# A change to a kernel

A Trainium2 kernel in raw Bass. Each change is traced through the code before it is run; then its result is given, and at the end why.

## The inputs

From the reference program:

~~~python
D_MODEL = 1024
BATCH = 1
SEQ = 512
DEPTH = 2
N_Q_HEADS = 8
N_KV_HEADS = 2
HEAD_DIM = 64
Q_GROUP = N_Q_HEADS // N_KV_HEADS
WINDOW = 128
BLOCK = 128
ROPE_THETA = 500000.0
ROT_DIM = HEAD_DIM // 4
ATTN_WIDTH = N_Q_HEADS * HEAD_DIM
KV_WIDTH = N_KV_HEADS * HEAD_DIM
NEG_INF = -1e30
CONV_WIDTH = D_MODEL // 2
CONV_K = 3
SSM_WIDTH = D_MODEL // 2
SSM_GROUP = 16
SSM_GROUPS = SSM_WIDTH // SSM_GROUP
SSM_STATE = 64
DT_MIN = 1e-3
DT_MAX = 1e-1
N_BRANCH = 3
GATE_WIDTH = N_BRANCH * D_MODEL
FFN_HIDDEN = -(-8 * D_MODEL // (3 * 256)) * 256
NORM_EPS = 1e-6
IN_SIZES = (ATTN_WIDTH, KV_WIDTH, KV_WIDTH, CONV_WIDTH, CONV_WIDTH, CONV_WIDTH, SSM_WIDTH, GATE_WIDTH)
IN_COLS = sum(IN_SIZES)
IN_SPLITS = tuple(int(v) for v in np.cumsum(IN_SIZES)[:-1])
DEPTH_2 = 1
V_DIM = 2 * HEAD_DIM
N_HEADS = D_MODEL // V_DIM
D_QK = 2 * N_HEADS * HEAD_DIM
D_V = N_HEADS * V_DIM
D_CONV = D_MODEL
CONV_WIDTH_2 = 31
D_FF = 4 * D_MODEL
N_BRANCH_2 = 2
N_MOD = 6
Q_BLOCK = 128
def setup_inputs(seed=0):
    out = dict(first_inputs(seed))
    for name, value in second_inputs(seed + 1).items():
        if name != "x":
            out[name + "_2"] = value
    return out
def setup_inputs(seed=0):
    import zlib
    import numpy as np
    out = dict(_drawn_inputs(seed))
    spreads = {}
    factors = {'ssm_a_re': 200.0,
     'lambda_q2_2': 8.0,
     'lambda_k2_2': 8.0,
     'b_gate': 4.754,
     'attn_sinks': 3.469,
     'ssm_a_im': 40.224,
     'ssm_b_re': 55.024,
     'ssm_b_im': 55.296,
     'ssm_c_re': 56.288,
     'ssm_c_im': 55.144,
     'ssm_log_dt': 44.096}
    for name, (base, spread) in spreads.items():
        noise = np.random.default_rng([zlib.crc32(name.encode()), seed]).standard_normal(out[name].shape)
        drawn = base * np.exp(spread * noise) if base else spread * noise
        out[name] = __import__('jax').numpy.asarray(drawn.astype(out[name].dtype))
    for name, factor in factors.items():
        out[name] = (out[name] * factor).astype(out[name].dtype)
    return out
~~~

## The kernel

This version passes the check below. Parts that the changes do not touch are left out, as marked.

~~~python
import concourse.bass as bass
from concourse import mybir
from contextlib import ExitStack, contextmanager
import itertools
import math
F32 = mybir.dt.float32
F32R = mybir.dt.float32r
ALU = mybir.AluOpType
ACT = mybir.ActivationFunctionType
AX = mybir.AxisListType
P = 128
T = 512
NB = T // P
D = 1024
KD = D // P
DEPTH = 2
# ... lines 17 to 24 left out
SSM_TILES = 4
STEP = 4
NC = T // STEP
# ... lines 28 to 36 left out
IN_U, IN_K, IN_V, IN_Q, IN_CB, IN_CC, IN_CX, IN_G = 2304, 512, 640, 0, 768, 1280, 1792, 2816
# ... lines 38 to 65 left out
    def __init__(self, eng, sem, reached=0):
        self.eng, self.sem, self.base, self.k = eng, sem, 0, reached
    def done(self, ins):
        ins.then_inc(self.sem, 1)
        self.k += 1
        self.eng.wait_ge(self.sem, self.base + self.k)
# ... lines 72 to 82 left out
def build(nc, d):
    with ExitStack() as top:
        stage = [""]
        def sb(stack, name, shape, dt=F32):
            return stack.enter_context(nc.sbuf_tensor("sb_" + stage[0] + name, shape, dt))
        all_sems = []
        def sem(name):
            s = top.enter_context(nc.semaphore(name))
            all_sems.append(s)
            return s
# ... lines 93 to 96 left out
        ident = sb(top, "ident", [P, P])
        band = sb(top, "band", [P, 2 * P])
        ones = sb(top, "ones", [P, 2])
# ... lines 100 to 106 left out
        (a_hi, a_hi_32), (a_lo, a_lo_32), (b_hi, b_hi_32), (b_lo, b_lo_32), (c_pair, c_pair_32) = (
            both_kinds(n) for n in ("a_hi", "a_lo", "b_hi", "b_lo", "c_pair"))
# ... lines 109 to 111 left out
        norm_gains = sb(top, "norm_gains", [P, 2, KD])
        ps = top.enter_context(nc.psum_tensor("ps", [P, 8, T], F32))
# ... lines 114 to 117 left out
        powers = sb(first_block, "powers", [P, 2, STEP - 1, DEPTH, 16])
# ... lines 119 to 133 left out
        scaled = sem("scaled")
        next_hi = sem("next_hi")
        next_square = sem("next_square")
# ... lines 137 to 143 left out
        spread = sem("spread")
# ... lines 145 to 150 stand in the diff
                assert nums == list(range(nums[0], nums[-1] + 1))
                nc.sync.sem_clear(range(nums[0], nums[-1] + 1))
        before = [0]
        def place(u, turn0):
            return (before[0] + u) % SLOTS, turn0 + (before[0] + u) // SLOTS
        def load_unit(sp, u, src, turn0=0):
# ... lines 157 to 163 left out
        def round_unit(act, u, turn0=0):
# ... lines 165 to 168 left out
            act.activation(w_hi[:, s, :], raw[:, s, :], ACT.Copy).then_inc(hi_done[s], 1)
# ... lines 170 to 176 left out
        def multiply_unit(pe, u, outs, rhs, first, last, turn0=0, only=None, ready=None, between=None,
# ... lines 178 to 182 left out
            for o, out in enumerate(outs):
# ... lines 184 to 187 left out
                for i, (hi, lo) in enumerate(rhs):
                    if ready is not None and o == 0:
                        ready(i)
                    at = i * n + o * P
# ... lines 192 to 205 left out
        def dve_add_squares(dve, steps, sq, before=0, turn=0):
# ... lines 207 to 238 left out
        def dve_rest(dve, steps, tiles, gain, h_hi, h_lo, sq, total=0):
# ... lines 240 to 252 left out
        LAM = [(powers[:, 0, i, :, :], powers[:, 1, i, :, :]) for i in range(STEP - 1)]
# ... lines 254 to 268 left out
        def act_keep_row(act, row):
            act.wait_ge(spread, 1)
            act.activation(row, ps[:, SPREAD_BANK, :], ACT.Copy).then_inc(row_kept, 1)
        def act_normed(act, tiles, src, h_hi):
            for kt in tiles:
                act.wait_ge(normed, kt + 1)
                act.activation(h_hi[:, kt, :], src[:, kt, :], ACT.Copy).then_inc(h_hi_done, 1)
# ... lines 276 to 284 left out
        SUM_BANK, SPREAD_BANK = 7, 6
# ... lines 286 to 310 left out
        at1 = {g: i for i, g in enumerate(G1)}
        KV_AT = at1[("kv", 0)]
        ATT_AT = at1[("co", 3)]
# ... lines 314 to 319 stand in the diff
        ANGLES_AT = {2: 0, 5: 1, 7: 2, 10: 3}
# ... lines 321 to 327 stand in the diff
        c_powers = sem("c_powers")
# ... lines 329 to 335 stand in the diff
        ssm_y_free = sem("ssm_y_free")
# ... lines 337 to 362 left out
        first_spread = sem("first_spread")
        x_scaled = sem("x_scaled")
        pair_scaled = sem("pair_scaled")
# ... lines 366 to 372 stand in the diff
        vt_done = sem("vt_done")
        conv_done = sem("conv_done")
# ... lines 375 to 377 left out
        parts = sem("parts")
        part_kept = sem("part_kept")
        glu_done = sem("glu_done")
        rope_sin = sem("rope_sin")
        tap_made = sem("tap_made")
        tap_summed = sem("tap_summed")
        half_w_done = sem("half_w_done")
# ... lines 385 to 391 stand in the diff
        x_renewed = sem("x_renewed")
# ... lines 393 to 439 left out
        def mixer1(l, loaded, rounded, following):
# ... lines 441 to 443 left out
            with ExitStack() as st:
                h_hi, h_lo = a_hi, a_lo
                s_hi, s_lo = c_pair[:, 0:4, :], c_pair[:, 4:8, :]
                ga, gs = b_hi_32, b_lo_32
                m = sb(st, "m", [P, KD, T])
                u = sb(st, "u", [P, 4, T])
                qkv = sb(st, "qkv", [P, 7 * T])
                trig = sb(st, "trig", [P, 2, 2 * T])
                bT = sb(st, "bT", [P, 2, 4, P])
                cT = sb(st, "cT", [P, 2, 4, P])
# ... lines 454 to 458 left out
                bias = biases[:, l, :]
# ... lines 460 to 465 left out
                q = qkv[:, 0:4 * T].rearrange("p (a t) -> p a t", a=4)
                k = qkv[:, 4 * T:6 * T].rearrange("p (a t) -> p a t", a=2)
                vtok = qkv[:, 6 * T:7 * T].rearrange("p (n c) -> p n c", n=NB)
                n_pow = STEP + 1
# ... lines 470 to 476 stand in the diff
                arg, argr = (ga[:, i:i + 2, :].rearrange("p a t -> p (a t)") for i in (4, 6))
                xo = gs[:, 0:2, :].rearrange("p r (j c) -> p r j c", j=4)
# ... lines 479 to 484 stand in the diff
                pt = trig[:, 1, :].rearrange("p (h b q) -> p h b q", h=4, b=2)
                def pcol(name, i, w=1):
                    return par[:, P1[name][0] + i:P1[name][0] + i + w]
# ... lines 488 to 494 left out
                with nc.Block(no_gpsimd_drain=True) as block:
                    @block.sync
                    def _(sp):
# ... lines 498 to 508 left out
                        for t, src in ((rot[:, :], d["const"][:, CONST["rot1"][0]:CONST["rot1"][1]]),
# ... lines 510 to 516 stand in the diff
                        for gi, (name, p) in enumerate(G1):
# ... lines 518 to 526 left out
                            else:
                                at = {"u": IN_U, "kv": IN_K, "q": IN_Q, "cc": IN_CC, "cx": IN_CX, "cb": IN_CB,
# ... lines 529 to 546 left out
                    def _(pe):
# ... lines 548 to 550 left out
                            pe.matmul(ps[:, 7 - i % 2, :], rot[:, :], src, start=True, stop=True).then_inc(c7_full, 1)
# ... lines 552 to 590 stand in the diff
                            for n in range(STEP):
                                pe.matmul(ps[:, 4, n * NC:T], lags[:, n, :], u[:, ct, 0:T - n * NC], start=n == 0, stop=False,
                                          skip_group_check=True)
                            for n in range(STEP):
# ... lines 595 to 612 left out
                        def probs(a):
# ... lines 614 to 617 left out
                            for hh in range(GROUP):
                                for b in range(0 if n else 1, 2):
                                    at = (hh * 2 + b) * P
# ... lines 621 to 634 left out
                        for gi, (name, p) in enumerate(G1):
# ... lines 636 to 668 left out
                            for i in range(n_u):
# ... lines 670 to 689 left out
                                if l and gi == 0 and i == 1:
                                    pe_sum(pe, ga, SUM_BANK, square_sum, 1)
                                if i == 0 and 1 <= a <= 8:
# ... lines 693 to 710 stand in the diff
                                pe.wait_ge(lags_done, SSM_TILES)
                                rotate(0, k[:, 0, :])
                                for n in range(NB):
                                    ins = pe.transpose(ps[:, 6, n * P:(n + 1) * P], vT[:, n * P:(n + 1) * P], ident[:, :])
# ... lines 715 to 721 left out
                    def _(act):
# ... lines 723 to 733 left out
                        def squared_x(tiles):
                            for kt in tiles:
                                out = ga[:, kt, :] if kt < 4 else ps[:, kt, :]
                                act.activation(out, x[:, kt, :], ACT.Square).then_inc(squares, 1)
# ... lines 738 to 763 left out
                        act.activation(trig[:, 0, 0:T].rearrange("p (n c) -> p n c", n=STEP),
                                       ps[:, SPREAD_BANK, :].rearrange("p (c n) -> p n c", n=STEP), ACT.Copy).then_inc(row_kept, 1)
# ... lines 766 to 774 left out
                        def angles(ct):
# ... lines 776 to 778 left out
                            args.done(act.activation(argr[:, :], argr[:, :], ACT.Identity, bias=bias[:, 26:27]))
                        def sines(ct):
                            act.wait_ge(frac_done, ct + 1)
                            if ct:
# ... lines 783 to 798 stand in the diff
                            act.wait_ge(s_max, 2 * a + 2)
# ... lines 800 to 807 left out
                        def pt_copy(a):
# ... lines 809 to 812 left out
                            act.activation(pt[:, :, b0:, :], src[:, :, b0:, :], ACT.Copy).then_inc(pt_done, 1)
# ... lines 814 to 820 left out
                        def prod_round(dst, src, scale, wait=True):
# ... lines 822 to 824 left out
                            act.activation(dst, src, ACT.Copy, scale=scale).then_inc(prod_hi, 1)
                        act.wait_ge(h_lo_done, len(rest) + KD)
                        for gi, (name, p) in enumerate(G1):
                            a = gi - ATT_AT
                            two = slice(2 * p, 2 * p + 2)
# ... lines 830 to 837 stand in the diff
                            prefetch(START1[gi] + 1 + AHEAD)
# ... lines 839 to 850 left out
                            if name == "ao" and p == 0:
                                multiplied(act, START1[at1[("gs", 3)]] + 1)
                                act.wait_ge(ys_done, 4)
                                prod_round(h_hi[:, 0:4, :], u[:, :, :], 0.5, wait=False)
# ... lines 855 to 860 stand in the diff
                                emptied(act, gi - 1)
                                act_next(act, range(2 * p - 2, 2 * p), next_gain, b_hi, [a_hi_32[:, 4, :]] + MS, lambda kt: None)
                            if name in ("q", "cc", "kv"):
                                full(act, gi)
                                if name == "kv":
                                    act.wait_ge(ssm_y, SSM_TILES)
                                    step.done(act.activation(k[:, 0, :], src[:, 0, :], ACT.Copy))
                                    act.activation(vT, src[:, 1, :], ACT.Copy).then_inc(done, 1)
                                else:
                                    if name == "cc" and p == 1:
                                        emptied(act, at1[("cx", 0)])
                                    act.activation(q[:, two, :] if name == "q" else cc, src, ACT.Copy).then_inc(done, 1)
                            elif name in ("gc", "ga", "gs"):
# ... lines 874 to 877 left out
                                if name == "ga" and p == 0:
                                    act.wait_ge(ssm_x, SSM_TILES)
                                if name == "gs" and p == 0:
                                    act.wait_ge(ssm_y, SSM_TILES)
# ... lines 882 to 884 left out
                                step.done(act.activation(dst[:, 0, :], src[:, 0, :], ACT.Tanh, scale=0.5,
                                                         bias=bias[:, b:b + 1]))
                                act.activation(dst[:, 1, :], src[:, 1, :], ACT.Tanh, scale=0.5,
                                               bias=bias[:, b + 1:b + 2]).then_inc(done, 1)
# ... lines 889 to 891 left out
                            elif name == "gl":
# ... lines 893 to 895 left out
                                act.activation(q[:, 0:2, :], src, ACT.Tanh, scale=0.5).then_inc(done, 1)
# ... lines 897 to 901 left out
                    def _(dve):
# ... lines 903 to 1038 left out
                        def c_matrices(ct):
                            if ct >= 2:
                                dve.wait_ge(ssm_y, ct - 1)
                            shape = [P, 4, n_pow, 32]
# ... lines 1043 to 1046 left out
                            w1, w2 = (scr[:, i * 2 * T:i * 2 * T + 4 * n_pow * 32].rearrange("p (j k h) -> p j k h", j=4, k=n_pow)
# ... lines 1048 to 1050 left out
                            step.done(tt(w2, c_im, g_im, ALU.mult))
                            step.done(tt(out[:, 0, :, :, :], w1, w2, ALU.subtract))
                            step.done(tt(w1, c_re, g_im, ALU.mult))
# ... lines 1054 to 1064 stand in the diff
                            step.done(tt(bpow[:, 0, :, :], w1, w2, ALU.subtract))
# ... lines 1066 to 1071 stand in the diff
                        pl = Count(dve, prod_lo)
                        def prod_rest(dst_lo, dst_hi, src, scale):
# ... lines 1074 to 1080 left out
                        def states(ct):
                            dve.wait_ge(trig_done, ct + 1)
                            dve.wait_ge(bu_full, ct + 1)
# ... lines 1084 to 1232 left out
        def ffn1(l, loaded, rounded, following):
# ... lines 1234 to 1249 left out
            with ExitStack() as st:
# ... lines 1251 to 1261 left out
                with nc.Block(no_gpsimd_drain=True) as block:
# ... lines 1263 to 1321 left out
                    def _(pe):
# ... lines 1323 to 1387 left out
                        pe.wait_ge(mod_read, 1)
# ... lines 1389 to 1394 stand in the diff
                        for n in range(rounded, SLOTS):
# ... lines 1396 to 1398 left out
                        act.wait_ge(ada_par, 32 if mixes else 64)
                        act.activation(c_col[:, 1, :], c_col[:, 0, :], ACT.Tanh, scale=0.5).then_inc(ada_th, 1)
                        def gate(c, u, turn0):
                            multiplied(act, u, turn0)
                            if isinstance(c, int) and c == 0:
                                act.wait_ge(scaled, 1)
# ... lines 1405 to 1416 left out
                        def both_squares(tiles):
                            for kt in tiles:
                                if kt < 4:
                                    act.wait_ge(down_free, 2 * last - 1)
# ... lines 1421 to 1428 stand in the diff
                        multiplied(act, 2)
# ... lines 1430 to 1440 left out
                        for n in range(ups):
# ... lines 1442 to 1444 left out
                            if n == ups - 1:
                                act.wait_ge(ada_parts, 1)
                                for part, bank in zip(of_parts, part_banks):
                                    act.activation(part, bank, ACT.Copy).then_inc(ada_kept, 1)
# ... lines 1449 to 1459 left out
                    def _(dve):
# ... lines 1461 to 1536 left out
                        for at, n in ((0, 16), (16, 8)):
                            there = l * (2 * ADA_BLOCKS) + at
                            dst, b, src = mod[:, there:there + n], b_ada[:, at:at + n], ps[:, 6, at:at + n]
# ... lines 1540 to 1556 stand in the diff
                                else:
# ... lines 1558 to 1566 stand in the diff
            down_at, up_at = (1, 3), (0, 2)
# ... lines 1568 to 1576 left out
            h_hi, h_lo, sq, sums = b_hi, b_lo, c_pair_32, a_hi_32
            hid_hi, hid_lo = hid[:, 0, :, :, :], hid[:, 1, :, :, :]
            th, act_in = pairs[:, 0, :, :], pairs[:, 1, :, :]
            scale = ffn_gains
# ... lines 1581 to 1782 left out
        at2 = {g: i for i, g in enumerate(G2)}
        COL2 = {"ua": 0, "ub": D, "q": 2 * D, "k": 3 * D, "v": 4 * D, "gc": 5 * D, "ga": 6 * D}
# ... lines 1785 to 1790 stand in the diff
        ITEMS2 = [(h, n) for h in range(HEADS2) for n in range(NB)]
# ... lines 1792 to 1807 left out
        def mixer2(st, loaded, rounded, following):
# ... lines 1809 to 1838 left out
            def sum_at(i):
                hd, n = ITEMS2[i]
                at = 4 * n + hd % 4
                return first_sums[hd // 4][:, at:at + 1]
            of_parts = [sq[:, 7, :], sq[:, 0, :], k[:, 0, :], k[:, 1, :]]
            tap_sum, tap_prod = gc[:, 4, :], [gc[:, 5 + m, :] for m in range(3)]
            half_w = pr[:, 1, 1, 256:256 + SIDE_TAPS * KD]
            def pcol(name, i=0, w=1):
                return par[:, P2[name][0] + i:P2[name][0] + i + w]
# ... lines 1848 to 1853 left out
            def sync(sp):
# ... lines 1855 to 1866 left out
                for gi in range(len(G2)):
# ... lines 1868 to 1871 left out
                    if gi == at2[("wo", 0)]:
                        sp.wait_ge(spilled, 16)
                        sp.wait_ge(s_full, len(ITEMS2))
                        sp.dma_start(q[:, :, :].rearrange("p k t -> p (k t)"), spill).then_inc(x_back, 16)
                for n in range(SLOTS):
                    load_unit(sp, UNITS2 + n, following(n))
            def gpsimd(pool):
                pool_steps, roped = Count(pool, pool_step), Count(pool, rope_done)
                summed = Count(pool, tap_summed)
                for un in range(UNITS2 + AHEAD):
                    if un == 0:
                        pool.wait_ge(mean_done, 1)
                        for cols, done in ((slice(NB, 2 * NB), rstd_done), (slice(0, NB), first_root)):
                            pool.tensor_tensor(rstd[:, cols], rstd[:, cols], neg_half[:, cols], ALU.pow)\
# ... lines 1886 to 1900 stand in the diff
# ... lines 1901 to 1915 left out
                for n in range(2):
                    root = rstd[:, NB * n:NB * n + NB]
                    pool.wait_ge(mean_done, 5 + n)
                    pool.tensor_tensor(root, root, neg_half[:, 0:NB], ALU.pow).then_inc(rstd_done, 1)
                pool.wait_ge(x_back, 16)
                for kt in range(KD):
# ... lines 1922 to 1930 left out
                    if kt < ON_POOL[0]:
# ... lines 1932 to 1941 stand in the diff
# ... lines 1942 to 1979 left out
                def sum_parts(src, tiles, bank):
# ... lines 1981 to 1984 left out
                    ins.then_inc(parts, 1)
# ... lines 1986 to 2109 left out
            def scalar(act):
# ... lines 2111 to 2124 left out
                def exps(i):
# ... lines 2126 to 2130 left out
                    for c in range(2):
                        ed.done(act.activation(pr[:, i % 2, c, 0:w], ps[:, 4 + c, 0:w], ACT.Exp,
                                               bias=stat[i % 2][:, 2 + c:3 + c],
                                               accum_out=stat[i % 2][:, 5:6] if c else sum_at(i)))
                def pt_copy(i):
# ... lines 2136 to 2138 left out
                    act.activation(pt[:, i % 2, 0:w], ps[:, 6, 0:w], ACT.Copy).then_inc(pt_done, 1)
# ... lines 2140 to 2148 left out
                def prod_round(dst, src, scale):
                    n_prod[0] += 1
                    act.wait_ge(prod_ready, n_prod[0])
                    act.activation(dst, src, ACT.Copy, scale=scale).then_inc(prod_hi, 1)
                for gi, (name, p) in enumerate(G2):
# ... lines 2154 to 2165 left out
                    tap_half = gi - CONV_AT
                    if 0 <= tap_half < 2 * KD:
                        kt = tap_half // 2
# ... lines 2169 to 2181 stand in the diff
                            act.activation(sq[:, kt, :], conv[:, kt, :], ACT.Square).then_inc(squares, 1)
                    for half in range(HALVES):
                        if (gi, half) in KEEP_AT:
# ... lines 2185 to 2187 left out
                            act.wait_ge(parts, n + 1)
                            act.activation(of_parts[n], ps[:, bank, :], ACT.Copy).then_inc(part_kept, 1)
# ... lines 2190 to 2200 left out
                        for hd in HEADS_AT.get((gi, half), []):
                            act.wait_ge(clipped, hd + 1)
# ... lines 2203 to 2205 left out
                    if name == "wo" and p == 3:
                        act.wait_ge(xy_done, 7)
                        act.activation(conv[:, 6, :], src[:, 0, :], ACT.Square).then_inc(squares, 1)
                        step.done(act.activation(att[:, 6, :], src[:, 0, :], ACT.Identity, scale=gain_post[:, 6:7], bias=0.0))
                    full(act, gi)
                    if name == "ua":
                        if p:
                            act.wait_ge(glu_done, p)
                        act.activation(glu_a, src, ACT.Copy).then_inc(done, 1)
                    elif name == "ub":
                        act.activation(glu_b, src, ACT.Tanh, scale=0.5).then_inc(done, 1)
                    elif name in ("q", "k"):
                        if name == "q" and p == 0:
                            act.wait_ge(glu_done, 4)
                        if name == "q":
                            act.activation(q[:, two, :], src, ACT.Copy, scale=HD ** -0.5).then_inc(done, 1)
                        else:
                            act.activation(k[:, two, :], src, ACT.Copy).then_inc(done, 1)
                    elif name == "v":
                        if p == 2:
                            act.wait_ge(conv_done, 2 * KD)
# ... lines 2227 to 2271 left out
            def vector(dve):
# ... lines 2273 to 2280 left out
                first, second = rstd[:, 0:NB], rstd[:, NB:2 * NB]
# ... lines 2282 to 2315 left out
                step.done(stt(x_squares, ps[:, SUM_BANK, NB:2 * NB], 1.0 / D, first, ALU.mult, ALU.mult))
                step.done(tt(x_squares, x_squares, first, ALU.mult))
                cd = Count(dve, conv_done)
# ... lines 2319 to 2325 stand in the diff
                        if j == 0:
                            step.done(ts(acc, src, w, None, ALU.mult))
                        else:
# ... lines 2329 to 2335 stand in the diff
                def maxima(i):
# ... lines 2337 to 2607 left out
        half = rot // 2
# ... lines 2609 to 2624 left out
def _lay_out(v):
# ... lines 2626 to 2636 left out
    bT = np.zeros((DEPTH, 4, 2, 16, 2, 4, 2, 64), np.float32)
    cT = np.zeros((DEPTH, 2, 64, 2, 4, 4, 2, 16), np.float32)
    bS = np.zeros((DEPTH, 2, 64, 2, 4, 4, 2, 16), np.float32)
    for n, (bn, cn) in enumerate((("ssm_b_re", "ssm_c_re"), ("ssm_b_im", "ssm_c_im"))):
        b = f[bn].reshape(DEPTH, 4, 4, 2, 64, 16)
        c = f[cn].reshape(DEPTH, 4, 4, 2, 16, 64)
        for g in range(2):
# ... lines 2644 to 2649 stand in the diff
        _cols(f["norm_final"]), _cols(s2["c"]), _cols(s2["b_ada"]), _cols(s2["pre_norm1"]), _cols(s2["post_norm1"]),
        _cols(s2["conv_b"]), _cols(s2["conv_ln_g"]), _cols(s2["conv_ln_b"]),
        _cols(s2["conv_b_out"]), _cols(s2["head_norm"]), _cols(s2["pre_norm2"]), _cols(s2["post_norm2"]),
# ... lines 2653 to 2659 stand in the diff
        ins[n] = f[n]
# ... lines 2661 to 2678 left out
~~~

## The check

Each version is built for the chip and then run in the instruction-level simulator with its race detector on. The run must end, and the outputs must be finite and agree with the reference within bounds. A version can fail by a data race, a semaphore race, a deadlock, NaN or inf, wrong values, a read of memory that it has not written, or a refusal by the build. The simulator fills memory that was never written with NaN and refuses most reads of bytes that still belong to an earlier tile.

## Change 1, to the kernel above

~~~diff
--- before.py
+++ after.py
@@ -145,6 +145,8 @@
         normed = sem("normed")
         h_hi_done = sem("h_hi_done")
         h_lo_done = sem("h_lo_done")
+        square_weights = a_lo_32[:, 0, 0:32 * KD].rearrange("p (k m) -> p k m", k=KD)
+        square_picks, squares_kept = a_lo_32[:, 2, 0:2], a_lo_32[:, 1, :]
         def phase_end(*sets):
             for sems in sets:
                 nums = sorted(s.num for s in sems)
@@ -314,6 +316,8 @@
         MATRICES_AT = {3: 0, 5: 1, 7: 2, 9: 3}
         INPUTS_AT = {4: 0, 6: 1, 8: 2, 11: 3}
         MID_OUTPUTS_AT = {6: 0, 8: 1, 13: 3}
+        U_SPREAD_AT = {2: (0, 1, 2), 10: (3, )}
+        B_LOADED_AT = {5: 1, 7: 2, 9: 3}
         END_OUTPUTS_AT = {10: 2}
         C_POWERS_AT = {4: 1, 6: 2, 8: 3}
         B_POWERS_AT = {4: 0, 6: 1, 8: 2, 10: 3}
@@ -321,7 +325,8 @@
         SINES_AT = {3: 0, 6: 1, 8: 2, 11: 3}
         SINES_AT_0 = 3
         STATES_AT = {5: 0, 7: 1, 9: 2, 12: 3}
-        LAGS_AT = {5: 0, 7: 1, 9: 2, 11: 3}
+        LAGS_AT = {4: 0, 6: 1, 8: 2, 11: 3}
+        LAG_BANK = 5
         GELU_AT = {6: 0, 8: 1, 11: 2, 13: 3}
         ITEMS = [(n, g) for n in range(NB) for g in range(NKV)]
         lag_full = sem("lag_full")
@@ -329,7 +334,7 @@
         b_powers = sem("b_powers")
         lags_done = sem("lags_done")
         turns_done = sem("turns_done")
-        bu_half = sem("bu_half")
+        spread_full = sem("spread_full")
         bu_full = sem("bu_full")
         ssm_x = sem("ssm_x")
         ssm_y = sem("ssm_y")
@@ -366,7 +371,7 @@
         spilled = sem("spilled")
         clipped = sem("clipped")
         rstd_kept = sem("rstd_kept")
-        x_back = sem("x_back")
+        x_back = b_loaded = sem("x_back_b_loaded")
         heads_done = sem("heads_done")
         exps_done = sem("exps_done")
         vt_full = sem("vt_full")
@@ -385,7 +390,7 @@
         rope_done = sem("rope_done")
         pool_step = sem("pool_step")
         first_tile = sem("first_tile")
-        xy_done = sem("xy_done")
+        xy_done = u_spread = sem("xy_done_u_spread")
         sums_added = sem("sums_added")
         row_copied = sem("row_copied")
         y_scaled = sem("y_scaled")
@@ -470,7 +475,8 @@
                 cl_w = 2 * 4 * n_pow * 32
                 cpow = [qkv[:, b * cl_w:(b + 1) * cl_w].rearrange("p (r j k h) -> p r j k h", r=2, j=4, k=n_pow)
                         for b in range(2)]
-                bpow = qkv[:, 2 * cl_w:2 * cl_w + 2 * (STEP - 1) * P].rearrange("p (r q x) -> p r q x", r=2, q=STEP - 1)
+                bpow = qkv[:, 2 * cl_w:2 * cl_w + 8 * P].rearrange("p (r j x) -> p r j x", r=2, j=4)
+                by_step = sb(st, "by_step", [P, 2, 16, STEP])
                 scr = ga[:, 0:4, :].rearrange("p a t -> p (a t)")
                 cross = scr[:, 0:2 * T].rearrange("p (r j c) -> p r j c", r=2, j=4)
                 v1, v2 = ga[:, 2, :], ga[:, 3, :]
@@ -479,6 +485,7 @@
                 lags = gs[:, 2, :].rearrange("p (d x) -> p d x", d=STEP)
                 yn = gs[:, 3, :]
                 gconv, vT, yw = gs[:, 4:6, :], gs[:, 6, :], gs[:, 7, :]
+                u_steps = [gs[:, 4 + min(ct, 2), :] for ct in range(SSM_TILES)]
                 bS = trig[:, 1, :].rearrange("p (r x) -> p r x", r=2)
                 sines_t = trig[:, 0, :].rearrange("p (f j c) -> p f j c", f=2, j=4)
                 sc = trig[:, 0, :].rearrange("p (h k) -> p h k", h=4)
@@ -510,7 +517,7 @@
                                        (trow[:, :], d["const"][:, CONST["t"][0]:CONST["t"][0] + NC]),
                                        (cos_t, d["const"][:, CONST["cos1"][0]:CONST["cos1"][1]]),
                                        (sin_t[:, :], d["const"][:, CONST["sin1"][0]:CONST["sin1"][1]]),
-                                       (bT[:, :, :, :], d["bT"][l, :, :, :, :]), (cT[:, :, :, :], d["cT"][l, :, :, :, :]),
+                                       (bT[:, :, :, :], d["bT"][l, 0, :, :, :, :]), (cT[:, :, :, :], d["cT"][l, :, :, :, :]),
                                        (bS, d["bS"][l, :, :, :])):
                             sp.dma_start(t, src).then_inc(small_in, 16)
                         win = d["w_in"]
@@ -552,39 +559,35 @@
                         def matrices(ct):
                             if ct:
                                 pe.wait_ge(b_powers, ct)
-                                pe.wait_ge(lags_done, ct)
+                            else:
+                                pe.wait_ge(c_powers, 1)
                             for part in range(2):
-                                for n in range(STEP - 1):
-                                    for j in range(4):
-                                        s = 4 * ct + j
-                                        pe.matmul(ps[32 * j:32 * j + 32, 6 + part, n * P:(n + 1) * P],
-                                                  LAM[STEP - 2 - n][part][:, l, s:s + 1].to_broadcast([P, 32]), ident[:, :],
-                                                  start=True, stop=True)
+                                for j in range(4):
+                                    w = by_step[:, part, 4 * ct + j:4 * ct + j + 1, :].to_broadcast([P, 32, STEP])
+                                    ins = pe.matmul(ps[:, 6 + part, j * P:(j + 1) * P], w, ident[:, :], start=True,
+                                                    stop=True)
+                            ins.then_inc(spread_full, 1)
+                        def lag_matrices(ct):
                             pe.wait_ge(c_powers, ct + 1)
                             for j in range(4):
-                                r = slice(32 * j, 32 * j + 32)
                                 for part in range(2):
-                                    ins = pe.matmul(ps[r, 6, (STEP - 1) * P:STEP * P],
+                                    ins = pe.matmul(ps[32 * j:32 * j + 32, LAG_BANK, 0:P],
                                                     bS[:, part, ct * P + 32 * j:ct * P + 32 * j + 32],
                                                     cpow[ct % 2][:, part, j, 0:STEP, :],
                                                     start=part == 0, stop=part == 1)
                             ins.then_inc(lag_full, 1)
                         def inputs(ct):
                             pe.wait_ge(b_powers, ct + 1)
+                            pe.wait_ge(u_spread, 16 * 4 * (ct + 1))
+                            pe.wait_ge(lags_done, ct + 1)
                             if ct:
                                 pe.wait_ge(ssm_y_free, ct)
-                            for half in range(2):
-                                if half:
-                                    pe.wait_ge(bu_half, ct + 1)
+                            for j in range(4):
                                 for part in range(2):
-                                    for n in range(STEP):
-                                        for j in (half, half + 2):
-                                            r = slice(32 * j, 32 * j + 32)
-                                            w = bT[r, part, ct, :] if n == STEP - 1 else bpow[r, part, n, :]
-                                            at = 256 * half + P * part
-                                            ins = pe.matmul(ps[:, 4 + j // 2, at:at + P], w, u[r, ct, n * NC:(n + 1) * NC],
-                                                            start=n == 0, stop=n == STEP - 1)
-                                ins.then_inc(bu_full if half else bu_half, 1)
+                                    at = 256 * (j % 2) + P * part
+                                    ins = pe.matmul(ps[:, 4 + j // 2, at:at + P], bpow[:, part, j, :],
+                                                    u_steps[ct][:, j * NC:(j + 1) * NC], start=True, stop=True)
+                            ins.then_inc(bu_full, 1)
                         def outputs(ct):
                             pe.wait_ge(ssm_x, ct + 1)
                             pe.wait_ge(lags_done, ct + 1)
@@ -693,18 +696,21 @@
                                     values(a - 1)
                                 if i == 0 and gi in MID_OUTPUTS_AT:
                                     outputs(MID_OUTPUTS_AT[gi])
+                                    if MID_OUTPUTS_AT[gi] + 1 < SSM_TILES:
+                                        lag_matrices(MID_OUTPUTS_AT[gi] + 1)
                             if gi in INPUTS_AT:
-                                if INPUTS_AT[gi] == 0:
-                                    pe.wait_ge(scaled, 2)
                                 inputs(INPUTS_AT[gi])
                             if gi in END_OUTPUTS_AT:
                                 outputs(END_OUTPUTS_AT[gi])
+                                lag_matrices(END_OUTPUTS_AT[gi] + 1)
                             if gi in MATRICES_AT:
                                 if MATRICES_AT[gi] == 0:
                                     pe.wait_ge(small_in, 7 * 16)
                                     if l == 0:
                                         pe.wait_ge(par_dve, 3)
                                 matrices(MATRICES_AT[gi])
+                                if MATRICES_AT[gi] == 0:
+                                    lag_matrices(0)
                             if gi == KV_AT + 2:
                                 emptied(pe, KV_AT)
                                 pe.wait_ge(b_powers, SSM_TILES)
@@ -783,16 +789,25 @@
                                 act.wait_ge(ssm_x, ct)
                             trigs.done(act.activation(trig[:, 0, :], arg[:, :], ACT.Sin, scale=-TURN))
                         def keep_lags(ct):
-                            act.wait_ge(b_powers, ct + 1)
+                            act.wait_ge(lag_full, ct + 1)
                             if ct:
                                 act.wait_ge(ssm_y, ct)
                             for j in range(4):
                                 r = slice(32 * j, 32 * j + 32)
-                                ins = act.activation(lags[r, :, r], ps[r, 6, (STEP - 1) * P:STEP * P].rearrange("p (d h) -> p d h", d=STEP),
+                                ins = act.activation(lags[r, :, r], ps[r, LAG_BANK, 0:P].rearrange("p (d h) -> p d h", d=STEP),
                                                      ACT.Copy)
                                 if j < 3:
                                     step.done(ins)
                             ins.then_inc(lags_done, 1)
+                        def spread_u(ct):
+                            act.wait_ge(scaled, ct // 2 + 1)
+                            if ct == 3:
+                                act.wait_ge(bu_full, 3)
+                            for j in range(4):
+                                act.dma_start(u_steps[ct][:, j * NC:(j + 1) * NC], u[32 * j:32 * j + 32, ct, :])                                    .then_inc(u_spread, 16)
+                        def load_b(ct):
+                            act.wait_ge(b_powers, ct)
+                            act.dma_start(bT[:, :, :, :], d["bT"][l, ct, :, :, :, :]).then_inc(b_loaded, 16)
                         def exps(a):
                             n, g = ITEMS[a]
                             lo = 0 if n else P
@@ -830,8 +845,10 @@
                             done = acc_free[gi % 2]
                             if 1 <= a <= 8:
                                 pt_copy(a - 1)
-                            if gi in LAGS_AT:
-                                keep_lags(LAGS_AT[gi])
+                            for ct in U_SPREAD_AT.get(gi, ()):
+                                spread_u(ct)
+                            if gi in B_LOADED_AT:
+                                load_b(B_LOADED_AT[gi])
                             if gi - 1 in GELU_AT:
                                 act.wait_ge(gelu_in, GELU_AT[gi - 1] + 1)
                                 act.activation(yw, yw, ACT.Tanh, scale=math.sqrt(2 / math.pi)).then_inc(gelu_th, 1)
@@ -855,6 +872,8 @@
                             if name not in HALF:
                                 prefetch(START1[gi] + 2 + AHEAD)
                             src = banks(gi)
+                            if gi in LAGS_AT:
+                                keep_lags(LAGS_AT[gi])
                             if name == "mx" and p:
                                 if p == 1:
                                     full(act, at1[("so", 3)])
@@ -1054,11 +1073,12 @@
                             step.done(tt(w2, c_im, g_re, ALU.mult))
                             cp.done(stt(out[:, 1, :, :, :], w1, -1.0, w2, ALU.mult, ALU.subtract))
                         def b_matrices(ct):
-                            dve.wait_ge(lag_full, ct + 1)
-                            shape = [P, STEP - 1, P]
-                            b_re, b_im = (bT[:, r, ct, :].unsqueeze(1).to_broadcast(shape) for r in range(2))
-                            l_re, l_im = (ps[:, 6 + r, 0:(STEP - 1) * P].rearrange("p (n x) -> p n x", n=STEP - 1) for r in range(2))
-                            w1, w2 = (scr[:, i * 2 * T:i * 2 * T + (STEP - 1) * P].rearrange("p (n x) -> p n x", n=STEP - 1)
+                            dve.wait_ge(spread_full, ct + 1)
+                            if ct:
+                                dve.wait_ge(b_loaded, 16 * ct)
+                            b_re, b_im = (bT[:, r, :, :] for r in range(2))
+                            l_re, l_im = (ps[:, 6 + r, :].rearrange("p (j x) -> p j x", j=4) for r in range(2))
+                            w1, w2 = (scr[:, i * 2 * T:i * 2 * T + T].rearrange("p (j x) -> p j x", j=4)
                                       for i in range(2))
                             step.done(tt(w1, l_re, b_re, ALU.mult))
                             step.done(tt(w2, l_im, b_im, ALU.mult))
@@ -1066,6 +1086,10 @@
                             step.done(tt(w1, l_im, b_re, ALU.mult))
                             step.done(tt(w2, l_re, b_im, ALU.mult))
                             bp.done(tt(bpow[:, 1, :, :], w1, w2, ALU.add))
+                        for n in range(STEP - 1):
+                            step.done(dve.tensor_copy(by_step[:, :, :, n], powers[:, :, STEP - 2 - n, l, :]))
+                        step.done(dve.memset(by_step[:, 0, :, STEP - 1], 1.0))
+                        step.done(dve.memset(by_step[:, 1, :, STEP - 1], 0.0))
                         c_matrices(0)
                         n_prod = [0]
                         pr = Count(dve, prod_ready)
@@ -1389,6 +1413,13 @@
                         go_down(last - 1, last_u + ups + 2, 0, 1, (last - 1) % 2, bank=LAST_DOWN_BANK, stop=False)
                         go_down(last, last_u + ups + 3, 0, 1, last % 2, bank=LAST_DOWN_BANK, start=False,
                                 tile_done=None if mixes else down_tile)
+                        if not mixes:
+                            for kt in range(KD):
+                                pe.wait_ge(next_square, kt + 1)
+                                g = slice(32 * (kt % 4), 32 * (kt % 4) + 32)
+                                ins = pe.matmul(ps[g, 0, :], square_weights[:, kt, :], a_hi_32[:, kt, :], start=kt < 4,
+                                                stop=kt >= 4)
+                            ins.then_inc(parts, 1)
                     @block.scalar
                     def _(act):
                         act_rest(act, rest, gain, h_hi, sq, lambda kt: act.wait_ge(x_ready, rest.index(kt) + 1))
@@ -1421,8 +1452,9 @@
                                 else:
                                     act.wait_ge(tile_added, kt - 3)
                                 act.activation(a_hi_32[:, kt, :], x[:, kt, :], ACT.Square).then_inc(next_square, 1)
-                                act.activation(a_lo_32[:, kt, :], x[:, kt, :], ACT.Square, scale=norm_gains[:, 0, kt:kt + 1])\
-                                    .then_inc(next_square, 1)
+                            if KD - 1 in tiles:
+                                act.wait_ge(parts, 1)
+                                act.activation(squares_kept, ps[:, 0, :], ACT.Copy).then_inc(part_kept, 1)
                         act_keep_row(act, row[:, :])
                         gate(0, 1, 0)
                         round_unit(act, SLOTS)
@@ -1540,17 +1572,17 @@
                             (step if at == 0 else Count(dve, mod_read)).done(
                                 tt(dst.rearrange("p (g m) -> p g m", m=NB), src.rearrange("p (m g) -> p g m", m=NB),
                                    b.rearrange("p (g m) -> p g m", m=NB), ALU.add))
+                        if not mixes:
+                            gain_f = norm_gains[:, 0, :]
+                            step.done(dve.memset(square_weights[:, :, :], 1.0))
+                            step.done(tt(square_weights[:, :, 1], gain_f, gain_f, ALU.mult))
+                            step.done(dve.tensor_reduce(square_picks, ident[:, :].rearrange("p (j c) -> p c j", c=32)[:, 0:2, :],
+                                                        AX.X, ALU.add))
                         multiplied(dve, last_u + ups + 1)
                         df.done(tt(x[:, 0:4, :], x[:, 0:4, :], ps[:, 0:4, :], ALU.add))
                         if mixes:
                             dve_next(dve, step, range(4), next_gain, a_hi, a_lo, [b_hi_32[:, kt, :] for kt in range(4)])
                         else:
-                            def add_squares(kt):
-                                for n, sums in enumerate((a_hi_32, a_lo_32)):
-                                    dve.wait_ge(next_square, 2 * kt + n + 1)
-                                    step.done(tt(sums[:, 0, :], sums[:, 0, :], sums[:, kt, :], ALU.add))
-                            for kt in range(1, 4):
-                                add_squares(kt)
                             for kt in range(4, KD):
                                 if kt < KD - 1:
                                     dve.wait_ge(down_tile, kt - 3)
@@ -1558,9 +1590,6 @@
                                     multiplied(dve, total - 1)
                                 Count(dve, tile_added, kt - 4).done(
                                     tt(x[:, kt, :], x[:, kt, :], ps[:, LAST_DOWN_BANK + kt - 4, :], ALU.add))
-                                if kt > 4:
-                                    add_squares(kt - 1)
-                            add_squares(KD - 1)
                 phase_end(ffn_sems)
         def ffn2(loaded, rounded, hid, pairs):
             chunks, ups, per = CHUNKS2, 2, 4
@@ -1785,6 +1814,14 @@
         CONV_AT = 2
         SIDE_TAPS = 6
         FIRST_SIDE = TAPS - SIDE_TAPS
+        ROTATED_FROM = 4
+        def side_taps(half):
+            kt = half // 2
+            return range(3, SIDE_TAPS) if half % 2 else range(1 if kt >= ROTATED_FROM else 0, 3)
+        def taps_made(half):
+            return sum(len(side_taps(h)) for h in range(half))
+        def taps_summed(half):
+            return taps_made(half) - (half + 1) // 2
         TAP_BANK = 5
         FIRST_BANK = 4
         LN_AT = 18
@@ -1886,15 +1923,15 @@
                                 .then_inc(done, 1)
                     half = (un - 1) // 2 - CONV_AT
                     if un % 2 == 0 and 0 <= half < 2 * KD:
-                        for m in range(3):
-                            if half % 2 == 0 and m == 0:
-                                if half:
-                                    pool.wait_ge(conv_done, half)
+                        if half and half % 2 == 0:
+                            pool.wait_ge(conv_done, half)
+                        for n, j in enumerate(side_taps(half)):
+                            if half % 2 == 0 and n == 0:
                                 continue
-                            pool.wait_ge(tap_made, 3 * half + m + 1)
-                            first = half % 2 == 0 and m == 1
-                            summed.done(pool.tensor_tensor(tap_sum, tap_prod[0] if first else tap_sum, tap_prod[m],
-                                                           ALU.add))
+                            pool.wait_ge(tap_made, taps_made(half) + n + 1)
+                            first = half % 2 == 0 and n == 1
+                            summed.done(pool.tensor_tensor(tap_sum, tap_prod[(j - 1) % 3] if first else tap_sum,
+                                                           tap_prod[j % 3], ALU.add))
                     if un % 2 == 1 and 11 <= un // 2 <= 18:
                         i = un // 2 - 11
                         dst = (q if i < 4 else k)[:, 2 * (i % 4):2 * (i % 4) + 2, :]
@@ -1932,10 +1969,9 @@
                         pool.wait_ge(y_scaled, kt + 1)
                     pool.tensor_tensor(x[:, kt, :], x[:, kt, :], q[:, kt, :], ALU.add).then_inc(x_renewed, 1)
             def tensor(pe):
-                for v, sums in enumerate((a_hi_32, a_lo_32)):
-                    for n in range(NB):
-                        ins = pe.matmul(ps[:, SUM_BANK, NB * v + n:NB * v + n + 1], sums[:, 0, n * P:(n + 1) * P],
-                                        ones[:, 0:1], start=True, stop=True)
+                for n in range(NB):
+                    ins = pe.matmul(ps[:, SUM_BANK, n:n + NB + 1:NB], squares_kept[:, n * P:(n + 1) * P], square_picks,
+                                    start=True, stop=True)
                 ins.then_inc(sums_done, 1)
                 pe_spread(pe, rstd[:, NB:2 * NB], SPREAD_BANK, rstd_done, 0)
                 h = [(h_hi[:, i, :], h_lo[:, i, :]) for i in range(KD)]
@@ -2169,13 +2205,12 @@
                         act.wait_ge(glu_done, kt // 2 + 1)
                         act.wait_ge(half_w_done, 1)
                         if tap_half:
-                            act.wait_ge(tap_summed, 5 * (tap_half // 2) + 2 * (tap_half % 2))
-                        for m in range(3):
-                            j = 3 * (tap_half % 2) + m
+                            act.wait_ge(tap_summed, taps_summed(tap_half))
+                        for j in side_taps(tap_half):
                             w = half_w[:, KD * j + kt:KD * j + kt + 1]
                             src = u[:, kt, FIRST_SIDE + j:FIRST_SIDE + j + T]
-                            bias = pcol("conv_b", kt) if j == 0 else 0.0
-                            act.activation(tap_prod[m], src, ACT.Identity, scale=w, bias=bias).then_inc(tap_made, 1)
+                            bias = pcol("conv_b", kt) if j == side_taps(2 * kt)[0] else 0.0
+                            act.activation(tap_prod[j % 3], src, ACT.Identity, scale=w, bias=bias).then_inc(tap_made, 1)
                     if gi == LN_AT + 1:
                         for kt in range(KD):
                             act.wait_ge(centred, kt + 1)
@@ -2319,7 +2354,7 @@
                 def taps(half):
                     kt = half // 2
                     acc = ps[:, TAP_BANK, :]
-                    first, last = (0, 13) if half % 2 == 0 else (13, FIRST_SIDE)
+                    first, last = (0, 13) if half % 2 == 0 else (13, FIRST_SIDE + side_taps(2 * kt)[0])
                     for j in range(first, last):
                         w = taps_w[:, KD * j + kt:KD * j + kt + 1]
                         src = u[:, kt, j:j + T]
@@ -2329,7 +2364,7 @@
                             ins = stt(acc, src, w, acc, ALU.mult, ALU.add)
                             (cd if j == 12 else step).done(ins)
                     if half % 2:
-                        dve.wait_ge(tap_summed, 5 * (kt + 1))
+                        dve.wait_ge(tap_summed, taps_summed(2 * kt + 2))
                         cd.done(stt(conv[:, kt, :], acc, 0.5, tap_sum, ALU.mult, ALU.add))
                 sm = Count(dve, s_max)
                 rdy = Count(dve, p_ready)
@@ -2644,6 +2679,8 @@
             bT[:, :, g, :, n, :, g, :] = b[:, :, :, g].transpose(0, 2, 4, 1, 3)
             cT[:, g, :, n, :, :, g, :] = c[:, :, :, g].transpose(0, 4, 1, 2, 3)
             bS[:, g, :, n, :, :, g, :] = b[:, :, :, g].transpose(0, 3, 1, 2, 4)
+    b_steps = np.broadcast_to(bT.reshape(DEPTH, 4, 32, 2, SSM_TILES, P).transpose(0, 4, 2, 3, 1, 5)[:, :, :, None],
+                              (DEPTH, SSM_TILES, 32, STEP, 2, 4, P))
     s2 = {n[:-2]: a[0] for n, a in f.items() if n.endswith("_2")}
     lambdas = np.concatenate([s2[n] for n in ("lambda_q1", "lambda_k1", "lambda_q2", "lambda_k2")])
     par2 = np.concatenate([
@@ -2653,7 +2690,7 @@
         _cols(s2["conv_w"]),
         np.broadcast_to(lambdas, (P, 256))], axis=1)
     ins = {"xT": f["x"][0].T, "par1": np.stack(par1), "par2": par2, "const": _consts(),
-           "bT": bT.reshape(DEPTH, P, 2, 4, P), "cT": cT.reshape(DEPTH, P, 2, 4, P),
+           "bT": b_steps.reshape(DEPTH, SSM_TILES, P, 2, 4, P), "cT": cT.reshape(DEPTH, P, 2, 4, P),
            "bS": bS.reshape(DEPTH, P, 2, 4 * P),
            "gains": np.concatenate([_cols(f[n][l]) for n in ("norm_mix", "norm_ffn") for l in range(DEPTH)], axis=1)}
     for n in ("w_in", "w_attn_o", "w_conv_o", "w_ssm_glu", "w_ssm_o", "w_mix_o", "w_ffn_in", "w_ffn_out"):
~~~

### Trace

1. Hunks in order.
- `square_weights`, `square_picks`, `squares_kept`: views of `a_lo_32` tiles 0, 2, 1.
- Schedules: new `U_SPREAD_AT`, `B_LOADED_AT`; `LAGS_AT` shifted; `LAG_BANK = 5`.
- Semaphores: `bu_half` becomes `spread_full`; `b_loaded` shares `x_back`; `u_spread` shares `xy_done`.
- mixer1 buffers: `bpow` to [P,2,4,P], new `by_step`, `u_steps` on gs tiles 4, 5, 6, 6; `bT` loaded per ct.
- PE: `matrices` writes banks 6 and 7, `lag_matrices` bank 5, `inputs` eight K=128 matmuls into banks 4 and 5.
- ACT: `keep_lags` moved, `spread_u` and `load_b` issue DMAs. DVE: `b_matrices` reshaped, `by_step` filled.
- ffn1: squares summed on PE into bank 0, copied by ACT; DVE adds removed.
- mixer2: side taps five instead of six from kt 4; first sums read `squares_kept`.
- Host: `bT` laid out as `b_steps`.

2. Layout of the state inputs. `b_steps` is [l, ct, x, n, part, j, col], so partition p = 4x+n. The weight `by_step[:, part, 4 * ct + j:4 * ct + j + 1, :]` broadcast to [P, 32, STEP] has column 4x+n, and the product with `ident` gives row 4x+n, column c = power n of state c. For n=0 the source is `powers[:, :, 2]`, for n=2 `powers[:, :, 0]`, and n=3 is 1 and 0, matching the old LAM order plus plain `bT`. The u DMA reads 32 rows of 512 and writes 128 rows of 128: row x, segment n lands in partition 4x+n. Both sides hold 16384 elements. Output columns `256 * (j % 2) + P * part` in bank 4+j//2 equal the old places. The algebra closes.

3. Space in qkv. `cl_w` = 2·4·5·32 = 1280, so `bpow` spans 2560 to 3584 and qkv is 7·512 = 3584. It fits exactly. It now covers all of vtok (3072 to 3584); the transposes from `vT` come after kv, which waits `ssm_y` 4. `by_step` costs 512 bytes per partition, small.

4. Is `by_step` written before PE reads it? DVE fills it with `step.done`, then runs `c_matrices(0)`; PE takes `pe.wait_ge(c_powers, 1)`. That orders it.

5. Bank 5. `lag_matrices(0)` at gi 3, copy by `keep_lags(0)` at gi 4 after `lag_full` 1, then `inputs(0)` waits `lags_done` 1. Middle trip: `lag_matrices(1)` follows `outputs(0)` at gi 6, which waited `ssm_x` 1, so DVE has read bank 5; `inputs(1)` waits `lags_done` 2. Last: `lag_matrices(3)` at the end of gi 10 after `outputs(2)`, copy at gi 11, `inputs(3)` at gi 11. No overlap of engines on the bank is seen.

6. Do these waits form a cycle? ACT gi 6 waits `lag_full` 2 and `ssm_y` 1, both from PE's middle of gi 6, which needs `lags_done` 1 (ACT gi 4) and `c_powers` 2 (DVE gi 4). `load_b(1)` at ACT gi 5 waits `b_powers` 1, made at DVE gi 4 from `spread_full` 1 (PE gi 3). `load_b(3)` at gi 9 waits `b_powers` 3 from DVE gi 8. Every edge points backwards.

7. Banks 6 and 7, `bpow` and `bT`. `matrices(ct)` waits `b_powers` ct, so DVE has finished reading the banks. `b_matrices(1)` at gi 6 follows `states(0)`, which waited `bu_full` 1, so `bpow` is free. `load_b(ct)` waits the last DVE read of `bT`. Only one B load is in flight, since `b_powers` ct already includes DVE's wait on the earlier load: `b_loaded` values 16, 32, 48 are unambiguous within a phase.

8. Is `u_spread` equally unambiguous? At gi 2, `U_SPREAD_AT = {2: (0, 1, 2), ...}` runs `spread_u` three times. Each issues four DMAs with `.then_inc(u_spread, 16)`. The only waits between are `scaled` 1, 1, 2; none is on `u_spread`. Twelve DMAs, 192 increments, may be in flight on one semaphore. PE then takes `pe.wait_ge(u_spread, 16 * 4 * (ct + 1))`: 64, 128, 192. For ct=0, the first four DMAs should give the 64, yet engines finish independently. With a slow engine holding one share of DMA 3, the other 15 engines can supply 64 from DMAs 0 to 4 or later. The Trainium skill's DMA page states this: two DMAs in flight sharing one semaphore let a wait pass before the earlier one has landed, and completion is not FIFO per issuing engine.

9. Does another wait close step 8? `inputs(0)` also waits `b_powers` 1 and `lags_done` 1. Neither follows from the u DMAs: `b_powers` comes from `spread_full` and `small_in`, `lags_done` from `lag_full`. ACT never waits on `u_spread`. So 64 and 128 can be met by different increments, and gs tile 4 can be read while still being written. The wait for ct=2 at 192 is the full total so far and is sound; ct=3 is issued after `bu_full` 3, which follows the 192, so 256 is sound too.

10. Clearing of the shared semaphores. Each mixer1 leaves 48 and 256 on the two; layer 1 and mixer2's `xy_done` 7 and `x_back` 16 need them at zero. The sets given to `phase_end` and their contents are left out, so this stays undecided.

11. gs tiles 4 and 5 against `gconv`: the gc positions are left out. `vT` is written after `ssm_y` 4, so tile 6 is free by then.

12. ffn1 sums. Weights are written by DVE before `df`'s add; ACT's squares wait `down_free`, PE waits `next_square`, so weights precede their read. Bank 0 is read by that add before `next_square` 1. Four quadrants with `start=kt < 4` clear only their own bits, and kt 4 to 7 add. `square_picks` has ones at p%32 = c, and output columns n, n+4 match the old ones. Earlier users of `a_lo` in ffn1 are not printed.

13. Side taps. kt<4: 3+3 products, 5 sums; kt≥4: 2+3, 4 sums. At half 8, `taps_made` = 24, `taps_summed` = 20; half 9: 26 and 21; half 10: 29 and 24. Pool's first sum there uses j=2, products 1 and 2. DVE then covers tap 25 itself, and the bias goes with j=1. Counts agree.

14. Weighing. The arithmetic, banks and waits otherwise hold. The fault met first is `pe.wait_ge(u_spread, 64)` with twelve DMAs sharing that semaphore; the unseen clears are the second risk and of the same kind. The doubt is whether the detector treats DMAs of one ACT queue as ordered. The forecast is a semaphore race at `inputs(0)`.

Verdict before the run: it fails with a semaphore race (chance of passing: 40 in 100).

### Result

The version was refused by the build.

~~~text
AssertionError: matmul: the stationary operand (lhsT) lowers to [[128, 128], [0, 32], [1, 4]], which must be a [K, M] pattern with exactly one free dimension (got 3 dims including the partition dim); slice or rearrange lhsT so its free dims merge (the compiler back end: "RHS AP can only have one free dimension")
  line 2569, in build: mixer1(l, SLOTS, AHEAD if l else 0, lambda n: first_of_ffn1(l, n))
  line 553, in mixer1: @block.tensor
  line 711, in _: matrices(MATRICES_AT[gi])
  line 567, in matrices: ins = pe.matmul(ps[:, 6 + part, j * P:(j + 1) * P], w, ident[:, :], start=True,
~~~

## Trying a fix

The message refuses a stationary operand `[[128, 128], [0, 32], [1, 4]]`: 128 partitions, then two free dims. They come from the `w = by_step[...].to_broadcast([P, 32, STEP])` line that the change put into `matrices`: step 0 over 32 rows x, then step 1 over four powers n. A repeated group cannot merge into one step, and column 4x+n needs exactly that order. A repair can give each matmul one broadcast column. With partitions ordered 32n+x, each power fills one quadrant through `to_broadcast([P, 32])`, as the old code did. The host `b_steps` and the rows written by `spread_u` must follow. Materialised weights would need more SBUF. The 16 DMAs per tile change the count; waiting for all issued ones also closes step 8's race.

~~~diff
--- before.py
+++ after.py
@@ -564,7 +564,8 @@
                             for part in range(2):
                                 for j in range(4):
-                                    w = by_step[:, part, 4 * ct + j:4 * ct + j + 1, :].to_broadcast([P, 32, STEP])
-                                    ins = pe.matmul(ps[:, 6 + part, j * P:(j + 1) * P], w, ident[:, :], start=True,
-                                                    stop=True)
+                                    for n in range(STEP):
+                                        w = by_step[:, part, 4 * ct + j, n:n + 1].to_broadcast([P, 32])
+                                        ins = pe.matmul(ps[32 * n:32 * n + 32, 6 + part, j * P:(j + 1) * P], w,
+                                                        ident[:, :], start=True, stop=True)
                             ins.then_inc(spread_full, 1)
                         def lag_matrices(ct):
@@ -579,5 +580,5 @@
                         def inputs(ct):
                             pe.wait_ge(b_powers, ct + 1)
-                            pe.wait_ge(u_spread, 16 * 4 * (ct + 1))
+                            pe.wait_ge(u_spread, 16 * 4 * STEP * max(ct + 1, 3))
                             pe.wait_ge(lags_done, ct + 1)
                             if ct:
@@ -805,5 +806,7 @@
                                 act.wait_ge(bu_full, 3)
                             for j in range(4):
-                                act.dma_start(u_steps[ct][:, j * NC:(j + 1) * NC], u[32 * j:32 * j + 32, ct, :])                                    .then_inc(u_spread, 16)
+                                for n in range(STEP):
+                                    act.dma_start(u_steps[ct][32 * n:32 * n + 32, j * NC:(j + 1) * NC],
+                                                  u[32 * j:32 * j + 32, ct, n * NC:(n + 1) * NC]).then_inc(u_spread, 16)
                         def load_b(ct):
                             act.wait_ge(b_powers, ct)
@@ -2680,6 +2683,6 @@
             cT[:, g, :, n, :, :, g, :] = c[:, :, :, g].transpose(0, 4, 1, 2, 3)
             bS[:, g, :, n, :, :, g, :] = b[:, :, :, g].transpose(0, 3, 1, 2, 4)
-    b_steps = np.broadcast_to(bT.reshape(DEPTH, 4, 32, 2, SSM_TILES, P).transpose(0, 4, 2, 3, 1, 5)[:, :, :, None],
-                              (DEPTH, SSM_TILES, 32, STEP, 2, 4, P))
+    b_steps = np.broadcast_to(bT.reshape(DEPTH, 4, 32, 2, SSM_TILES, P).transpose(0, 4, 2, 3, 1, 5)[:, :, None],
+                              (DEPTH, SSM_TILES, STEP, 32, 2, 4, P))
     s2 = {n[:-2]: a[0] for n, a in f.items() if n.endswith("_2")}
     lambdas = np.concatenate([s2[n] for n in ("lambda_q1", "lambda_k1", "lambda_q2", "lambda_k2")])
~~~

Every stationary operand of `matrices` now has one free dim, and powers, B rows and u rows all use partition 32n+x, so the sums stay the same. The first three spreads total 48 DMAs, or 768 increments, and the fourth brings 1024; no wait splits DMAs in flight. The larger count is a new risk. The left-out clears of the shared semaphores and the use of `gs` tiles 4 and 5 may still hide a fault, so the odds stay about even. Chance of passing: 54 in 100.

The patched version passed the check.

The run confirms that the patched version builds and agrees with the reference; it was not run on a chip. The patch cures the fault. It gives up eight matmuls for 32 and four copies for 16 per tile, and lets `inputs(0)` wait for later tiles. The `u_spread` hunk was not tested alone. "Materialised weights would need more SBUF" is false: `bpow` holds 2·4·128 elements and could take them before `b_matrices` overwrites it. In "as the old code did", the old quadrants held j; powers lay along columns.

## Why change 1 failed

The rule comes from the message: the stationary operand must be [K, M] with exactly one free dimension. Two free dims that each count more than one element merge only where the outer step equals the inner step times the inner count, here 1·4 = 4, and the broadcast's outer step is 0. The removed lines passed `LAM[STEP - 2 - n][part][:, l, s:s + 1].to_broadcast([P, 32])`, whose single free dimension had protected them.

On a chip. The build refuses this version, so no program exists and nothing reaches a chip.

The trace in hindsight. Step 2 went wrong. It quoted the very weight and gave its column as 4x+n, then ended with "The algebra closes". It assumed that a [P, 32, STEP] view with a zero step could stand as the stationary operand, and never wrote down its steps and counts. The replaced operand, with one broadcast dimension, showed the contrast. Step 4 checked who fills `by_step`, but not its form at the matmul. Step 14 then said that arithmetic, banks and waits otherwise hold; a refusal by the build comes before any race can be simulated.

The race of steps 8 and 9 was never simulated in the failing version, so no run confirms or refutes it. The patched version does not depend on the answer: its wait for ct 0 to 2 is `16 * 4 * STEP * max(ct + 1, 3)`, which is 768, all the increments of the 48 DMAs issued at gi 2. For ct 3 it is 1024, and those DMAs follow `bu_full` 3. The pass also shows that the clears left open in step 10 and the use of `gs` tiles 4 and 5 in step 11 raise no failure in this check.

To carry over. When a change gives a matmul a new stationary operand, by slicing, rearranging or `to_broadcast`, write out its step and count pairs and check that the free dims merge into one; a zero step outside a longer run does not.
